# A change to a kernel

A Trainium2 kernel in raw Bass. Each change is traced through the code before it is run; then its result is given, and at the end why.

## The inputs

From the reference program:

~~~python
D_MODEL = 1024
BATCH = 1
SEQ = 256
DEPTH = 2
CHUNK = 64
N_A_LAYERS = DEPTH // 2
N_B_LAYERS = DEPTH - N_A_LAYERS
EPS = 1e-6
MA_HEADS = 8
MA_QK = 64
MA_V = D_MODEL // MA_HEADS
MA_CONV = 4
MA_QK_COLS = 2 * MA_HEADS * MA_QK
MA_PROJ = MA_QK_COLS + 2 * D_MODEL + 2 * MA_HEADS
SB_HEADS = 16
SB_DIM = D_MODEL // SB_HEADS
SB_BLOCK = 128
PEER_HEADS = 8
PEER_NKEYS = 128
PEER_EXPERTS = PEER_NKEYS * PEER_NKEYS
PEER_QDIM = 256
PEER_TOPK = 16
PEER_BLOCK = 128
N_EVEN = (DEPTH + 1) // 2
N_ODD = DEPTH // 2
DIFF_HEADS = 4
DIFF_QK_DIM = 64
DIFF_V_DIM = 2 * DIFF_QK_DIM
ATTN_Q_BLOCK = 128
MOBA_HEADS = 4
MOBA_HEAD_DIM = 128
MOBA_BLOCK = 256
MOBA_TOPK = 3
MOBA_Q_CHUNK = 64
DIFF_QK_W = DIFF_HEADS * 2 * DIFF_QK_DIM
DIFF_V_W = DIFF_HEADS * DIFF_V_DIM
MOBA_W = MOBA_HEADS * MOBA_HEAD_DIM
HY_IN_W = 2 * DIFF_QK_W + DIFF_V_W + 3 * MOBA_W
HY_MIX_W = DIFF_V_W + MOBA_W
GLA_HEADS = 4
GLA_K_W = D_MODEL // 2
GLA_V_W = D_MODEL
GLA_DK = GLA_K_W // GLA_HEADS
LN_EPS = 1e-5
def setup_inputs(seed=0):
    out = dict(first_inputs(seed))
    for name, value in second_inputs(seed + 1).items():
        if name != "x":
            out[name + "_2"] = value
    return out
def setup_inputs(seed=0):
    import zlib
    import numpy as np
    out = dict(_drawn_inputs(seed))
    spreads = {}
    factors = {'ada_b': 3.009,
     'norm_mix_g': 5.918,
     'norm_ffn_g': 4.028,
     'ma_hnorm_g': 7.322,
     'kv_ada_b': 8.0,
     'kv_norm_g': 7.892,
     'k_norm_g': 8.0,
     'sb_q_norm_g': 8.0,
     'diff_lambda_2': 2.998,
     'diff_subln_2': 30.19,
     'gla_b_gate_2': 8.0,
     'gla_norm_2': 26.594}
    for name, (base, spread) in spreads.items():
        noise = np.random.default_rng([zlib.crc32(name.encode()), seed]).standard_normal(out[name].shape)
        drawn = base * np.exp(spread * noise) if base else spread * noise
        out[name] = jnp.asarray(drawn.astype(out[name].dtype))
    for name, factor in factors.items():
        out[name] = (out[name] * factor).astype(out[name].dtype)
    return out
~~~

## The kernel

This version passes the check below. Parts that the changes do not touch are left out, as marked.

~~~python
import numpy as np
import concourse.bass as bass
from concourse import mybir
from concourse.alu_op_type import AluOpType as ALU
from contextlib import ExitStack
D = 1024
T = 256
TB = T // 128
RING = 4
SPLITS = 3
EPS = 1e-6
LN_EPS = 1e-5
# ... lines 13 to 19 left out
FIRST = {}
SPLIT_BEFORE, SPLIT_AT, SPLIT_TILES = {}, {}, []
N_TILES = 0
for _name, _n in TILES:
    FIRST[_name] = N_TILES
    if not _name.startswith("ada"):
        SPLIT_BEFORE[_name] = len(SPLIT_TILES)
        for _t in range(N_TILES, N_TILES + _n):
            SPLIT_AT[_t] = len(SPLIT_TILES)
# ... lines 29 to 32 left out
def build(nc, io, out):
# ... lines 34 to 40 left out
    with ctx:
        def sem(name):
            return ctx.enter_context(nc.semaphore(name))
# ... lines 44 to 57 left out
        mods = nc.dram_tensor("mods", (14, D), fp32, kind="Internal").ap()
# ... lines 59 to 61 left out
        rows = arena[:, 8 * T:8 * T + 3 * D].rearrange("p (r n) -> p r n", r=3)
        tok = arena[:, 8 * T + 3 * D:8 * T + 5 * D].rearrange("p (a n) -> p a n", a=TB)
        COMMON = 8 * T + 5 * D
        SHIFT, SCALE, GAIN = range(3)
        HIGH, REST = 0, 1
# ... lines 67 to 81 left out
        class Chain:
            def __init__(self, eng, name):
                self.eng, self.sem, self.n = eng, sem(name), 0
            def __call__(self, *instructions):
# ... lines 86 to 88 left out
                self.eng.wait_ge(self.sem, self.n)
# ... lines 90 to 99 left out
        mod_stored = sem("mod_stored")
        rows_in = sem("rows_in")
        gate_in = sem("gate_in")
        x_half = sem("x_first_half_ready")
        x_ready = sem("x_ready")
# ... lines 105 to 109 left out
        src_ready = sem("src_ready")
# ... lines 111 to 113 left out
        split_ready = sem("weight_split_ready")
# ... lines 115 to 124 left out
            for n, (s_part, m_part) in enumerate(order):
                mm = pe.matmul(out_, stationary(s_part), moving(m_part), start=start and n == 0, stop=stop and n == 2,
                               skip_group_check=True)
            return mm
        def split_w(t):
            return wsplit[:, SPLIT_AT[t] % SPLITS]
        def high_act(t):
            act.wait_ge(tile_full[t % RING], 16 * (t // RING + 1))
            if SPLIT_AT[t] >= SPLITS:
                act.wait_ge(tiles_used, SPLIT_TILES[SPLIT_AT[t] - SPLITS] + 1)
            act.activation(split_w(t)[:, HIGH, :], ring[:, t % RING, :], ACT.Copy).then_inc(high_ready, 1)
        def highs_act(t0, n):
# ... lines 137 to 142 stand in the diff
                pool.tensor_tensor(w[:, REST, :], ring[:, t % RING, :], w[:, HIGH, :].bitcast(fp32), ALU.subtract).then_inc(split_ready, 1)
        def lin_rows(t0, bank):
            for c in range(8):
                t = t0 + c
                pe.wait_ge(split_ready, SPLIT_AT[t] + 1)
                w = split_w(t)
                for tb in range(TB):
                    for half in range(2):
                        mm = passes(ps[:, bank + 2 * tb + half, :], lambda part: hTsplit[:, part, c, tb * 128:(tb + 1) * 128],
                                    lambda part: w[:, part, half * 512:(half + 1) * 512], c == 0, c == 7)
                mm.then_inc(tiles_used, 1)
        def lin_cols(t, dst):
            pe.wait_ge(split_ready, SPLIT_AT[t] + 1)
            w = split_w(t)
            for c in range(8):
                mm = passes(dst, lambda part: w[:, part, c * 128:(c + 1) * 128], lambda part: hTsplit[:, part, c, :], c == 0, c == 7)
# ... lines 159 to 161 left out
        def gate_w_act(src):
            act.activation(gate_w(HIGH), src, ACT.Copy).then_inc(gate_w_high, 1)
        def gate_w_dve(n, src):
            dve.wait_ge(gate_w_high, n + 1)
            dve.tensor_tensor(gate_w(REST), src, gate_w(HIGH).bitcast(fp32), ALU.subtract).then_inc(gate_w_ready, 1)
        X_TURNS = {9: 4, 13: 5, 14: 6, 16: 7}
        def src_count(n):
            return 2 * (n - sum(m < n for m in X_TURNS))
        def turn_pe(n, src):
            for g in range(4):
                tb, cg = divmod(g, 2)
                if cg == 0 and n in X_TURNS:
                    pe.wait_ge(x_ready if tb else x_half, X_TURNS[n])
                elif cg == 0:
                    pe.wait_ge(src_ready, src_count(n) + tb + 1)
                if g == 0 and n >= 1:
                    pe.wait_ge(turned_out, 4 * n)
                for q in range(4):
                    c = 4 * cg + q
                    mm = pe.transpose(ps[:, 4 + g, q * 128:(q + 1) * 128], src[:, tb, c * 128:(c + 1) * 128], ident[:])
                mm.then_inc(turned, 1)
        def turn_act(n, dst=hTsplit[:, HIGH]):
            for g in range(4):
                tb, cg = divmod(g, 2)
                act.wait_ge(turned, 4 * n + g + 1)
                act.activation(dst[:, 4 * cg:4 * cg + 4, tb * 128:(tb + 1) * 128],
                               ps[:, 4 + g, :].rearrange("p (q t) -> p q t", q=4), ACT.Copy).then_inc(turned_out, 1)
        def turn_rest_dve(n):
            for g in range(4):
                tb, cg = divmod(g, 2)
                part = lambda k: hTsplit[:, k, 4 * cg:4 * cg + 4, tb * 128:(tb + 1) * 128]
                dve.wait_ge(turned_out, 4 * n + g + 1)
                dve.tensor_tensor(part(REST), ps[:, 4 + g, :].rearrange("p (q t) -> p q t", q=4), part(HIGH).bitcast(fp32),
                                  ALU.subtract).then_inc(x_split_ready, 1)
# ... lines 196 to 203 left out
        def std_act(k, n, src, dst):
            act.wait_ge(var_ready, k + 1)
            act.activation(dst, src, ACT.Sqrt).then_inc(std_ready, 1)
        def rms_act(k, k_sq, junk):
            act.activation(stat[:, 8:9], ident[:, 0:1], ACT.Sqrt)
            for tb in range(TB):
                if k:
                    act.wait_ge(x_ready if tb else x_half, k)
                act.activation(junk[:, tb], x[:, tb], ACT.Square, accum_out=ss[:, tb:tb + 1]).then_inc(squares_ready, 1)
            std_act(k_sq, 2, var, std)
        def rms_dve(k, k_sq, arrived, count, scale, gain):
            dve.wait_ge(squares_ready, 2 * (k + 1))
            dve.tensor_scalar(var, ss, 1.0 / D, EPS, ALU.mult, ALU.add).then_inc(var_ready, 1)
            dve.wait_ge(arrived, count)
            scale_dve(scale, gain)
            dve.wait_ge(std_ready, k_sq + 1)
            after_dve(dve.reciprocal(rstd, std))
        def scale_dve(scale, gain):
            after_dve(dve.scalar_tensor_tensor(out=scale, in0=scale, scalar=1.0, in1=gain, op0=ALU.add, op1=ALU.mult))
        def modulate_dve(dst, shift, scale):
            for tb in range(TB):
                after_dve(dve.scalar_tensor_tensor(out=dst[:, tb], in0=x[:, tb], scalar=rstd[:, tb:tb + 1], in1=scale,
                                                   op0=ALU.mult, op1=ALU.mult))
                dve.tensor_tensor(dst[:, tb], dst[:, tb], shift, ALU.add).then_inc(src_ready, 1)
        def gated_residual_dve(k, gate, tmp, done_tiles):
            dve.wait_ge(tiles_used, done_tiles)
            dve.wait_ge(gate_in, 16 * (k + 1))
            for tb in range(TB):
                y = ps[:, 2 * tb:2 * tb + 2, :].rearrange("p a b -> p (a b)")
                after_dve(dve.tensor_tensor(tmp[:, tb], y, gate, ALU.mult))
                dve.tensor_tensor(x[:, tb], x[:, tb], tmp[:, tb], ALU.add).then_inc(x_ready if tb else x_half, 1)
        def ln_act(k):
            for tb in range(TB):
                act.wait_ge(ln_var, 2 * k + tb + 1)
                act.activation(std[:, tb:tb + 1], var[:, tb:tb + 1], ACT.Sqrt).then_inc(ln_std, 1)
# ... lines 239 to 245 stand in the diff
                after_dve(dve.scalar_tensor_tensor(out=x[:, tb], in0=x[:, tb], scalar=ALPHA, in1=y, op0=ALU.mult, op1=ALU.add))
                after_dve(dve.bn_stats(bn[:, tb, 0, :], x[:, tb, 0:512]), dve.bn_stats(bn[:, tb, 1, :], x[:, tb, 512:1024]))
                after_dve(dve.bn_aggr(agg[:, tb], bn[:, tb].rearrange("p a b -> p (a b)")))
                dve.tensor_scalar(var[:, tb:tb + 1], agg[:, tb, 1:2], LN_EPS, None, ALU.add).then_inc(ln_var, 1)
                after_dve(dve.scalar_tensor_tensor(out=x[:, tb], in0=x[:, tb], scalar=agg[:, tb, 0:1], in1=g, op0=ALU.subtract, op1=ALU.mult))
                dve.wait_ge(ln_std, 2 * k + tb + 1)
                after_dve(dve.reciprocal(rstd[:, tb:tb + 1], std[:, tb:tb + 1]))
                dve.scalar_tensor_tensor(out=x[:, tb], in0=x[:, tb], scalar=rstd[:, tb:tb + 1], in1=b,
                                         op0=ALU.mult, op1=ALU.add).then_inc(x_ready if tb else x_half, 1)
        c_col = stat[:, 64:72]
        silu_c = stat[:, 72:80]
        def ada_tile(t, c, bank, i=0):
# ... lines 258 to 262 left out
        def ada_row_pe(t0, bank, i=0):
            for c in range(8):
                ada_tile(t0 + c, c, bank, i)
        def ada_row_act(row, t0, bank, i=0):
            act.wait_ge(tiles_used, i * 16 + (t0 + 8))
            if row:
                act.wait_ge(mod_stored, i * 32 + 16 * row)
# ... lines 270 to 282 left out
                pe.wait_ge(mod_row_ready, i * 2 + (5 + b))
                ada_row_pe(FIRST["ada_d"] + 8 * b, 2 * (b % 2), i)
            with pe.Fori(0, 2) as i:
                row(0, i)
                row(1, i)
            row(4, 0)
        def ada_d_act():
            with act.Fori(0, 2) as i:
                for b in range(2):
                    ada_row_act(6 + b, FIRST["ada_d"] + 8 * b, 2 * b, i)
            ada_row_act(10, FIRST["ada_d"] + 32, 0)
        def ada_pool(first_row, n_rows):
# ... lines 295 to 312 stand in the diff
            pool.dma_start(dst, mods[row, :].partition_broadcast(128)).then_inc(gate_in, 16)
        PAIRS = 6
        def split_wait(before, p, i):
            pe.wait_ge(split_ready, i * (2 * PAIRS) + (before + p + 1))
        def dense_pe(t0, n, before, jbefore):
            def up(j, p, i, wait):
                split_wait(before, p, i)
                if wait:
                    pe.wait_ge(activated_ready, i * PAIRS + (jbefore + j - 2))
                w = wsplit[:, (before + p) % SPLITS]
                for c in range(8):
                    mm = passes(ps[:, 4 + j % 3, 0:T], lambda part: w[:, part, c * 128:(c + 1) * 128], lambda part: hTsplit[:, part, c, :],
# ... lines 325 to 346 left out
        def dense_act(t0, n, before, jbefore, func):
            def high(p, i):
                t = t0 + p
                act.wait_ge(tile_full[t % RING], i * (16 * 2 * PAIRS // RING) + 16 * (t // RING + 1))
                act.wait_ge(tiles_used, i * (2 * PAIRS) + (t0 + p - SPLITS + 1))
                act.activation(wsplit[:, (before + p) % SPLITS, HIGH, :], ring[:, t % RING, :], ACT.Copy).then_inc(high_ready, 1)
            def activate(j, p, i, wait):
                act.wait_ge(tiles_used, i * (2 * PAIRS) + (t0 + p + 1))
# ... lines 355 to 375 left out
        def dense_dve(t0, n, before, jbefore, factor):
            def rest(p, i):
                t = t0 + p
                dve.wait_ge(high_ready, i * (2 * PAIRS) + (before + p + 1))
                w = wsplit[:, (before + p) % SPLITS]
                dve.tensor_tensor(w[:, REST, :], ring[:, t % RING, :], w[:, HIGH, :].bitcast(fp32), ALU.subtract).then_inc(split_ready, 1)
# ... lines 382 to 385 left out
            def hidden_top(j, p, i, wait):
                dve.wait_ge(product_ready, i * PAIRS + (jbefore + j + 1))
                if wait:
                    dve.wait_ge(tiles_used, i * (2 * PAIRS) + (t0 + p + 1))
# ... lines 390 to 402 left out
            dve.wait_ge(split_ready, before + SPLITS)
# ... lines 404 to 427 left out
        ml_par, ml_gates, ml_fabs, ml_exp, ml_ln, ml_msum, ml_nm_ready = (sem("mlstm_" + s) for s in (
            "params_in", "gates_done", "f_abs_ready", "f_exp_ready", "f_ln_ready", "m_sum_ready", "exp_m_ready"))
# ... lines 430 to 435 left out
        def mlstm_pool():
# ... lines 437 to 439 left out
            for dst, src in ((ml_wg, io["ml_wg"]), (ml_bif, io["ml_bif"]), (ml_conv_w, io["ml_conv_w"]), (ml_mask, io["ml_mask"]),
                             (ml_sel, io["ml_sel"]), (ml_hnorm, io["ml_hnorm"].partition_broadcast(128))):
                pool.dma_start(dst, src).then_inc(ml_par, 16)
        def mlstm_pe():
# ... lines 444 to 462 left out
            for n, src in enumerate((ml_u, ml_nm)):
                for tb in range(TB):
                    at = 8 * (2 * n + tb)
                    mm = pe.transpose(ps[:, 0, at:at + 8], src[:, tb * 128:(tb + 1) * 128], ident[0:8, 0:8])
# ... lines 467 to 497 left out
        def mlstm_act():
# ... lines 499 to 503 left out
            turn_act(0)
            highs_act(ML_T, 3)
# ... lines 506 to 515 left out
            highs_act(ML_T + 11, 8)
# ... lines 517 to 520 left out
            highs_act(ML_T + 19, 5)
# ... lines 522 to 546 left out
            highs_act(FIRST["mlstm_out"], 3)
            std_act(1, 16, ml_stat[:, 1], ml_stat[:, 2])
            turn_act(1)
            highs_act(FIRST["mlstm_out"] + 3, 5)
        def mlstm_dve():
            rms_dve(0, 0, rows_in, 16 * 3, rows[:, SCALE], rows[:, GAIN])
            modulate_dve(tok, rows[:, SHIFT], rows[:, SCALE])
            dve.wait_ge(ml_par, 16 * 6)
            gate_w_dve(0, ml_wg)
            turn_rest_dve(0)
# ... lines 557 to 617 left out
            for tb in range(TB):
                r = ml_stat[:, 3, 8 * tb:8 * tb + 8].unsqueeze(2).broadcast_to([128, 8, 128])
                dve.tensor_tensor(ml_hh[:, tb], ml_hh[:, tb], r, ALU.mult).then_inc(src_ready, 1)
            turn_rest_dve(1)
# ... lines 622 to 639 left out
        (pr_par, pr_q_out, pr_scored, pr_s_out, pr_topped, pr_chosen, pr_exp_in, pr_exp, pr_cols_t, pr_cols_out, pr_onehots,
         pr_built, pr_routed, pr_staged, pr_onehots_j, pr_act_staged, pr_distance, pr_onehots_act) = (sem("peer_" + s) for s in (
             "params_in", "q_out", "scored", "scores_out", "topped", "chosen", "exp_in_ready", "exp_ready", "cols_turned",
             "cols_out", "onehots_ready", "routing_built", "routing_out", "places_staged", "onehots_j_ready", "places_staged_act", "distance_ready", "onehots_act_ready"))
        def peer_pool(l):
            pool.wait_ge(x_ready, 2 * l + 1)
# ... lines 646 to 649 left out
        def onehots_free(eng, l, a, i, first):
            if not first or a >= 4:
                eng.wait_ge(pr_built, i * 8 + (128 * l + a - 3))
# ... lines 653 to 669 left out
        def peer_gate_pool(l):
            pool.wait_ge(pr_built, 128 * (l + 1))
            load_gate(2 * l + 1, edge_b)
        def peer_pe(l, turn, tq, t0):
# ... lines 674 to 700 left out
            for n, src in enumerate((pr_sel[:, 0], pr_sel[:, 1], pr_g.rearrange("p a h k -> p a (h k)"))):
                for tb in range(TB):
                    at = 256 * (n % 2) + 128 * tb
                    mm = pe.transpose(ps[:, 6 + n // 2, at:at + 128], src[:, tb, :], ident[:])
# ... lines 705 to 724 left out
            dense_pe(t0, 128, SPLIT_BEFORE[f"peer{l}"], 128 * l)
        def peer_act(l, turn, k_sq, tq, t0):
            rms_act(2 * l + 1, k_sq, tok)
            highs_act(tq, 2)
            if l == 0:
                ada_row_act(5, FIRST["ada_c"], 4)
            turn_act(turn)
# ... lines 732 to 751 left out
            highs_act(t0, SPLITS)
# ... lines 753 to 774 left out
                act.wait_ge(pr_act_staged, i + (16 * l + 1))
                onehots_act(2, i, first)
                if not first:
                    routing_out(3, i, True)
                routing_out(0, i)
                onehots_act(7, i, first)
                routing_out(1, i)
                routing_out(2, i)
            act.wait_ge(pr_cols_out, 2 * (l + 1))
            turn(0, True)
            with act.Fori(1, 16) as i:
                turn(i, False)
# ... lines 787 to 793 stand in the diff
            def both(f):
                after_dve(*[f(tb) for tb in range(TB)])
            def top16(src, spare, val, idx):
                both(lambda tb: dve.max(val(tb)[:, 0:8], src(tb)))
                both(lambda tb: dve.max_index(idx(tb)[:, 0:8], val(tb)[:, 0:8], src(tb)))
                both(lambda tb: dve.match_replace(spare(tb), val(tb)[:, 0:8], src(tb), -3.0e38))
                both(lambda tb: dve.max(val(tb)[:, 8:16], spare(tb)))
                both(lambda tb: dve.max_index(idx(tb)[:, 8:16], val(tb)[:, 8:16], spare(tb)))
            for s in range(16):
                dve.wait_ge(pr_s_out, 16 * l + s + 1)
                top16(lambda tb: pr_s[:, s % 2, tb], lambda tb: pr_s2[:, tb], lambda tb: pr_val[:, tb, s], lambda tb: pr_idx[:, tb, s])
                dve.memset(stat[:, 253:254], 0.0).then_inc(pr_topped, 1)
# ... lines 806 to 833 left out
            dve.wait_ge(mod_stored, 16 * (14 if l else 11))
# ... lines 835 to 850 left out
                if isinstance(i, int):
                    return routing[:, :, j]
                return routing[:, :, bass.ds(i * PAIRS + j, 1)].rearrange("p t a -> p (t a)")
            dense_dve(t0, 128, SPLIT_BEFORE[f"peer{l}"], 128 * l, weights)
            gated_residual_dve(2 * l + 1, edge_b, tok, t0 + 256)
        sb = Place()
        sb_kvtok = sb(TB, D)
        sb_rows = sb(3, D)
        sb_kg, sb_qg, sb_neg, sb_bias, sb_tri, sb_one = sb(64), sb(64), sb(384), sb(384), sb(128), sb(128)
        sb_k, sb_q, sb_v, sb_sq = sb(TB, D), sb(TB, D), sb(TB, D), sb(TB, D)
        sb_kT, sb_qT = sb(8, T), sb(8, T)
        sb_abs, sb_sp, sb_lm, sb_ca, sb_a = sb(2, 384), sb(2, 384), sb(2, 384), sb(2, 384), sb(2, 384)
# ... lines 863 to 870 stand in the diff
            pool.wait_ge(x_ready, 2)
# ... lines 872 to 881 stand in the diff
            turn_pe(3, sb_kvtok)
            turned_split(3)
            lin_rows(SB_T, 0)
            lin_rows(SB_T + 8, 4)
            pe.wait_ge(sb_ev, 4)
            turn_pe(4, tok)
            ada_row_pe(FIRST["ada_f"], 0)
            pe.wait_ge(mod_row_ready, 13)
            turned_split(4)
            lin_rows(FIRST["sb_q"], 0)
            turn_pe(5, sb_k)
            turn_pe(6, sb_q)
            pe.wait_ge(sb_ev, 6)
            turned_all(6)
            pe.wait_ge(sb_par, 16 * 6)
# ... lines 897 to 899 left out
            def z(h):
                k, q = half(h)
                if h >= 2:
                    pe.wait_ge(sb_lm_r, h - 1)
                pe.matmul(ps[:, h % 2, 0:T], k[:, 0:128], q, start=True, stop=True)
                pe.matmul(ps[:, h % 2, T:384], k[:, 128:T], q[:, 128:T], start=True, stop=True).then_inc(sb_z, 1)
            def cumsum(h):
                k, q = half(h)
                pe.wait_ge(sb_lm_r, h + 1)
                if h >= 2:
                    pe.wait_ge(sb_ca_r, h - 1)
# ... lines 911 to 915 left out
                pe.matmul(o[:, T:384], sb_tri, lm[:, T:384], start=False, stop=True).then_inc(sb_cum, 1)
            def values(h):
                pe.wait_ge(sb_a_r, h + 1)
# ... lines 919 to 922 left out
                pe.matmul(ps[:, 6 + b, at:at + 64], a[:, T:384], v[:, 1], start=False, stop=True).then_inc(sb_pv, 1)
# ... lines 924 to 926 left out
                if g < 7:
                    z(2 * g + 2)
                    z(2 * g + 3)
                cumsum(2 * g)
                cumsum(2 * g + 1)
                for h in (2 * g - 2, 2 * g - 1):
                    if h >= 0:
                        values(h)
            values(14)
            values(15)
            turn_pe(7, sb_out)
            turned_split(7)
# ... lines 939 to 944 stand in the diff
            highs_act(SB_T + 2, 9)
            def out_of_psum(dst, bank, used):
                act.wait_ge(tiles_used, used)
                for tb in range(TB):
                    act.activation(dst[:, tb], ps[:, bank + 2 * tb:bank + 2 * tb + 2, :].rearrange("p a b -> p (a b)"), ACT.Copy).then_inc(sb_ev, 1)
            out_of_psum(sb_k, 0, SB_T + 8)
            highs_act(SB_T + 11, 5)
            out_of_psum(sb_v, 4, SB_T + 16)
            turn_act(4)
            highs_act(FIRST["sb_q"], 2)
            ada_row_act(12, FIRST["ada_f"], 0)
            highs_act(FIRST["sb_q"] + 2, 6)
            out_of_psum(sb_q, 0, FIRST["sb_q"] + 8)
            std_act(4, 64, sb_stat[:, 1], sb_stat[:, 2])
            turn_act(5, sb_kT)
            turn_act(6, sb_qT)
            def softplus(heads):
                for h in heads:
                    act.wait_ge(sb_z, h + 1)
                    if h >= 2:
                        act.wait_ge(sb_lm_r, h - 1)
                    act.activation(sb_abs[:, h % 2], ps[:, h % 2, 0:384], ACT.Abs).then_inc(sb_az, 1)
                for h in heads:
                    act.wait_ge(sb_az, h + 1)
                    act.activation(sb_abs[:, h % 2], sb_abs[:, h % 2], ACT.Exp, scale=-1.0).then_inc(sb_exp, 1)
                for h in heads:
                    act.wait_ge(sb_exp, h + 1)
                    act.activation(sb_abs[:, h % 2], sb_abs[:, h % 2], ACT.Ln, bias=1.0).then_inc(sb_l, 1)
            def part(h):
                act.wait_ge(sb_ca_r, h + 1)
                if h >= 2:
                    act.wait_ge(sb_pv, h - 1)
                act.activation(sb_a[:, h % 2], sb_ca[:, h % 2], ACT.Exp).then_inc(sb_a_r, 1)
            for g in range(8):
                softplus((2 * g, 2 * g + 1))
                for h in (2 * g - 2, 2 * g - 1):
                    if h >= 0:
                        part(h)
            part(14)
            part(15)
            highs_act(FIRST["sb_out"], 3)
            act.wait_ge(sb_pv, 16)
            for tb in range(TB):
                act.activation(sb_out[:, tb], ps[:, 4 + 2 * tb:6 + 2 * tb, :].rearrange("p a b -> p (a b)"), ACT.Copy).then_inc(src_ready, 1)
            turn_act(7)
            highs_act(FIRST["sb_out"] + 3, 5)
# ... lines 991 to 997 stand in the diff
            dve.wait_ge(sb_par, 16 * 6)
            after_dve(dve.tensor_scalar(sb_qg, sb_qg, 0.125, None, ALU.mult))
            for n, (src, seen) in enumerate(((sb_k, 0), (sb_q, 4))):
                for tb in range(TB):
                    dve.wait_ge(sb_ev, seen + tb + 1)
                    after_dve(dve.tensor_tensor(sb_sq[:, tb], src[:, tb], src[:, tb], ALU.mult))
                    after_dve(dve.tensor_reduce(sb_stat[:, 0, 32 * n + 16 * tb:32 * n + 16 * tb + 16],
                                                sb_sq[:, tb].rearrange("p (h v) -> p h v", h=16), AX.X, ALU.add))
                if n == 0:
                    turn_rest_dve(4)
            dve.tensor_scalar(sb_stat[:, 1], sb_stat[:, 0], 1.0 / 64, EPS, ALU.mult, ALU.add).then_inc(var_ready, 1)
            dve.wait_ge(std_ready, 5)
            after_dve(dve.reciprocal(sb_stat[:, 3], sb_stat[:, 2]))
            for n, (src, gain) in enumerate(((sb_k, sb_kg), (sb_q, sb_qg))):
                for tb in range(TB):
                    v = src[:, tb].rearrange("p (h v) -> p h v", h=16)
                    r = sb_stat[:, 3, 32 * n + 16 * tb:32 * n + 16 * tb + 16].unsqueeze(2).broadcast_to([128, 16, 64])
                    after_dve(dve.tensor_tensor(v, v, r, ALU.mult))
                    dve.tensor_tensor(v, v, gain.unsqueeze(1).broadcast_to([128, 16, 64]), ALU.mult).then_inc(src_ready, 1)
            def log1m(h):
                dve.wait_ge(sb_l, h + 1)
                after_dve(dve.scalar_tensor_tensor(out=sb_sp[:, h % 2], in0=ps[:, h % 2, 0:384], scalar=0.0, in1=sb_abs[:, h % 2],
                                                   op0=ALU.max, op1=ALU.add))
                if h >= 2:
                    dve.wait_ge(sb_cum, h - 1)
                dve.tensor_tensor(sb_lm[:, h % 2], sb_sp[:, h % 2], sb_neg, ALU.mult).then_inc(sb_lm_r, 1)
            def log_part(h):
                dve.wait_ge(sb_cum, h + 1)
                if h >= 2:
                    dve.wait_ge(sb_a_r, h - 1)
                dve.scalar_tensor_tensor(out=sb_ca[:, h % 2], in0=ps[:, 2 + h % 2, 0:384], scalar=0.0, in1=sb_bias,
                                         op0=ALU.min, op1=ALU.add).then_inc(sb_ca_r, 1)
# ... lines 1030 to 1034 left out
            turn_rest_dve(7)
            gated_residual_dve(2, sb_gate, tok, FIRST["sb_out"] + 8)
# ... lines 1037 to 1040 left out
        hy_cd, hy_sd, hy_cm, hy_sm = hy(TB, 32), hy(TB, 32), hy(TB, 64), hy(TB, 64)
        hy_mask, hy_subln, hy_lam = hy(384), hy(128), hy(4, 64)
        hy_lp, hy_l2 = hy(2, 64), hy(8)
        hy_s, hy_p, hy_w, hy_wT = hy(4, 384), hy(4, 384), hy(2, 384), hy(2, 384)
        hy_u = hy(2, 384)
        hy_nm, hy_sum, hy_r = hy(4, 4), hy(4, 2), hy(4, 2)
        hy_o, hy_sq = hy(TB, D), hy(TB, 512)
        hy_stat = hy(4, TB * 4)
        (hy_par, hy_ev, hy_lam_in, hy_lam_r, hy_sc, hy_nm_r, hy_p_r, hy_w_r, hy_t_d, hy_t_r, hy_pv, hy_o_r, hy_r_r) = (sem("hy_" + s) for s in (
            "params_in", "proj_out", "lambda_in", "lambda_exp", "scores_done", "neg_max_ready", "p_ready", "w_ready", "w_turned",
            "w_turned_out", "pv_done", "o_ready", "rsum_ready"))
        HY_T = FIRST["hy"]
# ... lines 1053 to 1064 stand in the diff
            lin_rows(HY_T, 0)
            lin_rows(HY_T + 8, 4)
            pe.wait_ge(hy_ev, 2)
            lin_rows(HY_T + 16, 0)
            pe.wait_ge(hy_ev, 6)
            turn_pe(10, hy_ropd)
            turn_pe(11, hy_ropm)
            turned_all(11)
            def scores(u):
                kind, h, n = UNITS[u]
                for m in range(n):
                    i = MAP_AT[u, m]
# ... lines 1077 to 1103 left out
            scores(0)
            scores(1)
            for u in range(8):
                if u < 6:
                    scores(u + 2)
                turn(u)
                if u:
                    values(u - 1)
            values(7)
            turn_pe(12, hy_o)
            turned_split(12)
            lin_rows(HY_T + 24, 0)
# ... lines 1116 to 1121 stand in the diff
                act.wait_ge(tiles_used, HY_T + 8 * n + 8)
                for tb in range(TB):
                    bank = 4 * (n % 2) + 2 * tb
                    act.activation(hy_h[:, tb, D * n:D * n + D], ps[:, bank:bank + 2, :].rearrange("p a b -> p (a b)"), ACT.Copy).then_inc(hy_ev, 1)
            turn_act(10, hy_qkT[:, 0:8])
            turn_act(11, hy_qkT[:, 8:16])
            act.wait_ge(hy_lam_in, 1)
            act.activation(hy_l2[:, 2:4], hy_l2[:, 0:2], ACT.Exp).then_inc(hy_lam_r, 1)
            def soft(u):
                kind, h, n = UNITS[u]
                scale = 64 ** -0.5 if kind == "d" else 128 ** -0.5
                for m in range(n):
# ... lines 1134 to 1167 left out
            highs_act(HY_T + 24, 3)
            turn_act(12)
            highs_act(HY_T + 27, 5)
            highs_act(FIRST["mlp0"], SPLITS)
            ln_act(0)
        def hy_dve():
            turn_rest_dve(9)
            dve.wait_ge(hy_par, 16 * 7)
# ... lines 1176 to 1179 left out
            def rope(src, dst, cos, sin, n, half):
                v = src.rearrange("p (n a f) -> p n a f", n=n, a=2)
                o = dst.rearrange("p (n a f) -> p n a f", n=n, a=2)
# ... lines 1183 to 1190 left out
            for tb in range(TB):
                last = rope(hy_h[:, tb, 0:1024], hy_ropd[:, tb], hy_cd[:, tb], hy_sd[:, tb], 16, 32)
                last.then_inc(src_ready, 1)
                dve.wait_ge(src_ready, src_count(10) + tb + 1)
            dve.wait_ge(hy_ev, 6)
            for tb in range(TB):
                last = rope(hy_h[:, tb, 1536:2560], hy_ropm[:, tb], hy_cm[:, tb], hy_sm[:, tb], 8, 64)
                last.then_inc(src_ready, 1)
                dve.wait_ge(src_ready, src_count(11) + tb + 1)
# ... lines 1200 to 1247 left out
            for tb in range(TB):
                o = hy_o[:, tb, 0:512].rearrange("p (h v) -> p h v", h=4)
                after_dve(dve.tensor_tensor(o, o, hy_stat[:, 3, 4 * tb:4 * tb + 4].unsqueeze(2).broadcast_to([128, 4, 128]), ALU.mult))
                dve.tensor_tensor(o, o, hy_subln.unsqueeze(1).broadcast_to([128, 4, 128]), ALU.mult).then_inc(src_ready, 1)
            turn_rest_dve(12)
            layer_norm_dve(0, HY_T + 32, rows[:, 0], rows[:, 1])
        def ln_pool(k, dst):
            pool.wait_ge(x_ready, 4 + k)
            for r, name in enumerate(("ln_mix_g", "ln_mix_b") if k % 2 == 0 else ("ln_ffn_g", "ln_ffn_b")):
                pool.dma_start(dst[:, r, :], io[name][k // 2, :].partition_broadcast(128)).then_inc(rows_in, 16)
# ... lines 1258 to 1261 left out
        def mlp_act(n, turn):
            turn_act(turn)
            dense_act(FIRST[f"mlp{n}"], 32, SPLIT_BEFORE[f"mlp{n}"], 256 + 32 * n, ACT.Relu)
            ln_act(2 * n + 1)
        def mlp_dve(n, turn):
            turn_rest_dve(turn)
            dense_dve(FIRST[f"mlp{n}"], 32, SPLIT_BEFORE[f"mlp{n}"], 256 + 32 * n, lambda j, i: activated[:, j % 3, :])
            layer_norm_dve(2 * n + 1, FIRST[f"mlp{n}"] + 64, rows[:, 0], rows[:, 1])
# ... lines 1270 to 1279 left out
        gl_ln_rows = gl_qd[:, 0:2]
        gl_pd, gl_po = gl(2, T), gl(2, 128)
        gl_o = gl(TB, D)
        gl_stat = gl(4, TB * 4)
        (gl_par, gl_one_set, gl_low_d, gl_low_r, gl_gd, gl_abs, gl_exp, gl_ln, gl_qk, gl_vr, gl_dec, gl_zeroed, gl_e, gl_qk_r, gl_att, gl_off, gl_p_r,
         gl_pv, gl_o_r) = (sem("gla_" + s) for s in (
             "params_in", "ones_set", "low_done", "low_out", "gate_done", "abs_ready", "exp_ready", "ln_ready", "qk_out", "v_r_out",
             "b_diff_ready", "decayed_zeroed", "decay_ready", "decayed_ready", "att_done", "off_out", "p_ready", "pv_done", "o_out"))
        GL_T = FIRST["gla"]
        def gla_zero_pool():
            pool.memset(gl_qd, 0.0).then_inc(gl_zeroed, 1)
            pool.memset(gl_kd, 0.0).then_inc(gl_zeroed, 1)
# ... lines 1292 to 1300 stand in the diff
            pe.wait_ge(gl_par, 16 * 5)
            pe.wait_ge(gate_w_ready, 2)
            for c in range(8):
                mm = passes(ps[0:16, 6, 0:T], lambda part: gate_w(part)[:, c, :], lambda part: hTsplit[:, part, c, :], c == 0, c == 7)
            mm.then_inc(gl_low_d, 1)
            for c in range(8):
                if c >= 2:
                    pe.wait_ge(gl_qk, c - 1)
                lin_cols(GL_T + c, ps[:, 4 + c % 2, 0:T])
                if c < 4:
                    pe.wait_ge(gl_low_r, 1)
                    if c >= 1:
                        pe.wait_ge(gl_abs, c)
                    pe.matmul(ps[:, 7, 0:T], gl_wu[:, c * 128:(c + 1) * 128], gl_low, start=True, stop=True).then_inc(gl_gd, 1)
            lin_rows(GL_T + 8, 0)
            pe.wait_ge(gl_qk, 8)
            pe.wait_ge(gl_abs, 4)
            lin_rows(GL_T + 16, 4)
            pe.wait_ge(gl_vr, 4)
            def head(lvl, src, h, lo):
                return src[:, lvl, h * T + lo:h * T + lo + 128]
# ... lines 1322 to 1338 left out
                    pe.wait_ge(gl_o_r, 2 * (h - 1))
                v, o = gl_v[:, :, 256 * h:256 * h + 256], ps[:, 6 + h % 2, :]
                pe.matmul(o[:, 0:256], gl_pd[:, h % 2, 0:128], v[:, 0], start=True, stop=True)
                pe.matmul(o[:, 256:512], gl_po[:, h % 2], v[:, 0], start=True, stop=False)
                pe.matmul(o[:, 256:512], gl_pd[:, h % 2, 128:T], v[:, 1], start=False, stop=True).then_inc(gl_pv, 1)
            pe.wait_ge(gl_qk_r, GLA_LEVELS)
            scores(0)
            for h in range(4):
                if h < 3:
                    scores(h + 1)
                values(h)
            turn_pe(15, gl_o)
# ... lines 1351 to 1360 stand in the diff
            for c in range(8):
                act.wait_ge(tiles_used, GL_T + c + 1)
                dst = gl_q[:, c, :] if c < 4 else gl_k[:, c - 4, :]
                act.activation(dst, ps[:, 4 + c % 2, 0:T], ACT.Copy, scale=128 ** -0.5 if c < 4 else 1.0).then_inc(gl_qk, 1)
                high_act(GL_T + c + 3)
                if c < 4:
                    act.wait_ge(gl_abs, c + 1)
                    act.activation(gl_l[:, c % 2], gl_l[:, c % 2], ACT.Exp, scale=-1.0).then_inc(gl_exp, 1)
                    act.wait_ge(gl_exp, c + 1)
                    act.activation(gl_l[:, c % 2], gl_l[:, c % 2], ACT.Ln, bias=1.0).then_inc(gl_ln, 1)
            for lvl in range(GLA_LEVELS):
                act.wait_ge(gl_dec, lvl + 1)
                d = gl_d[:, lvl % 2]
                act.activation(d, d, ACT.Exp).then_inc(gl_e, 1)
                high_act(GL_T + 11 + lvl)
            act.wait_ge(tiles_used, GL_T + 16)
            for tb in range(TB):
                act.activation(gl_v[:, tb], ps[:, 2 * tb:2 * tb + 2, :].rearrange("p a b -> p (a b)"), ACT.Copy).then_inc(gl_vr, 1)
            highs_act(GL_T + 19, 5)
            act.wait_ge(tiles_used, GL_T + 24)
# ... lines 1381 to 1388 left out
                act.wait_ge(gl_pv, h + 1)
                for tb in range(TB):
                    act.activation(gl_o[:, tb, 256 * h:256 * h + 256], ps[:, 6 + h % 2, 256 * tb:256 * tb + 256], ACT.Copy).then_inc(gl_o_r, 1)
            off(0)
            for h in range(4):
                if h < 3:
                    off(h + 1)
                outs(h)
            highs_act(GL_T + 24, 3)
            std_act(7, 8, gl_stat[:, 1], gl_stat[:, 2])
            turn_act(15)
            highs_act(GL_T + 27, 5)
# ... lines 1401 to 1410 stand in the diff
                dve.scalar_tensor_tensor(out=gl_l[:, h % 2], in0=gl_g[:, h % 2], scalar=-1.0, in1=gl_g[:, h % 2], op0=ALU.mult, op1=ALU.max).then_inc(gl_abs, 1)
            def running(h):
                dve.wait_ge(gl_ln, h + 1)
                g = gl_g[:, h % 2]
                after_dve(dve.scalar_tensor_tensor(out=g, in0=g, scalar=0.0, in1=gl_l[:, h % 2], op0=ALU.min, op1=ALU.subtract))
                after_dve(dve.tensor_scalar(g, g, 1.0 / 16, None, ALU.mult))
                after_dve(dve.tensor_tensor_scan(gl_b[:, h, :], gl_one, g, 0.0, ALU.mult, ALU.add))
            for h in range(4):
                logits(h)
                running(h)
            flat_b = gl_b.rearrange("p h t -> p (h t)")
            def halves(lvl, v):
# ... lines 1423 to 1467 left out
            for tb in range(TB):
                o = gl_o[:, tb].rearrange("p (h v) -> p h v", h=4)
                dve.tensor_tensor(o, o, gl_stat[:, 3, 4 * tb:4 * tb + 4].unsqueeze(2).broadcast_to([128, 4, 256]), ALU.mult).then_inc(src_ready, 1)
            turn_rest_dve(15)
            layer_norm_dve(2, GL_T + 32, gl_ln_rows[:, 0], gl_ln_rows[:, 1])
        block = ctx.enter_context(nc.Block())
        @block.sync
        def _(eng):
            eng.dma_start(x[:], io["x"]).then_inc(x_in, 16)
            eng.dma_start(c_col, io["c"]).then_inc(c_in, 16)
            for s in range(RING):
                eng.dma_start(ring[:, s, :], io["stream"][s]).then_inc(tile_full[s], 16)
            for name, n in TILES:
                t0 = FIRST[name]
                free, before = (split_ready, SPLIT_BEFORE[name]) if name in SPLIT_BEFORE else (tiles_used, t0)
                with eng.Fori(0, n // RING - (name == TILES[-1][0])) as i:
                    for s in range(RING):
                        eng.wait_ge(free, i * RING + (before + s + 1))
                        eng.dma_start(ring[:, s, :], io["stream"][bass.ds(i * RING + (t0 + RING + s), 1), :, :].rearrange("a p n -> p (a n)")).then_inc(tile_full[s], 16)
            for tb in range(TB):
                eng.wait_ge(x_ready if tb else x_half, 8)
                eng.dma_start(out.rearrange("b (a p) n -> p (b a) n", p=128)[:, tb], x[:, tb]).then_inc(out_done, 16)
            eng.wait_ge(out_done, 16 * TB)
        @block.gpsimd
        def _(eng):
            eng.dma_start(mods, io["ada_bias"]).then_inc(bias_in, 16)
            eng.dma_start(ident[:], io["ident"]).then_inc(consts_in, 16)
            eng.dma_start(iota[:], io["iota"]).then_inc(consts_in, 16)
            mlstm_pool()
            eng.wait_ge(bias_in, 16)
            ada_pool(0, 2)
            load_rows(0)
            ada_pool(2, 1)
            rests_pool(ML_T, 24)
            ada_pool(3, 2)
            load_gate(0, ml_gate)
            load_rows(1)
            rests_pool(FIRST["mlstm_out"], 8)
            peer_pool(0)
            rests_pool(FIRST["peer0q"], 2)
            ada_pool(5, 1)
            rests_pool(FIRST["peer0q"] + 2, 14)
            ada_pool(6, 5)
            rests_pool(FIRST["peer0"], SPLITS)
# ... lines 1512 to 1523 stand in the diff
            load_rows(3)
            rests_pool(FIRST["sb_out"], 8)
            peer_pool(1)
            rests_pool(FIRST["peer1q"], 16)
            ada_pool(13, 1)
# ... lines 1529 to 1537 stand in the diff
            gla_pool()
            rests_pool(GL_T, 24)
            eng.wait_ge(gl_att, 4)
            ln_pool(2, gl_ln_rows)
            rests_pool(GL_T + 24, 8)
            rests_pool(FIRST["mlp1"], SPLITS)
            ln_pool(3, rows)
            eng.wait_ge(mod_stored, 16 * 14)
        @block.tensor
        def _(eng):
            eng.wait_ge(consts_in, 32)
            eng.wait_ge(silu_c_ready, 1)
# ... lines 1550 to 1552 left out
            eng.wait_ge(mod_row_ready, 3)
# ... lines 1554 to 1562 left out
        def _(eng):
            eng.wait_ge(c_in, 16)
            eng.activation(silu_c, c_col, ACT.Silu).then_inc(silu_c_ready, 1)
            eng.wait_ge(x_in, 16)
            eng.wait_ge(consts_in, 32)
# ... lines 1568 to 1576 left out
        def _(eng):
            eng.wait_ge(consts_in, 32)
            eng.wait_ge(x_in, 16)
# ... lines 1580 to 1675 left out
~~~

## The check

Each version is built for the chip and then run in the instruction-level simulator with its race detector on. The run must end, and the outputs must be finite and agree with the reference within bounds. A version can fail by a data race, a semaphore race, a deadlock, NaN or inf, wrong values, a read of memory that it has not written, or a refusal by the build. The simulator fills memory that was never written with NaN and refuses most reads of bytes that still belong to an earlier tile. The race detector takes semaphore waits and drains, with what follows from them, as order. Queue order serves between TensorE's matmuls and transposes, except in the row-tile case below; on another engine it does not order a compute instruction's write after an earlier compute instruction's read, whatever the distance. It also counts as data races, when nothing orders them, two engines on one PSUM bank and 32-partition quadrant, reads included; two matmuls from different row tiles of one tiling mode into one bank and quadrant; and two Pool instructions in which different Q7 cores both read or both write the same 16 partitions, the cores being counted from each operand's start partition. A wait on an engine's compute instruction covers its earlier compute instructions. Most reads of SBUF or PSUM bytes last written under another tensor's name are refused, padding included.

## Change 1, to the kernel above

~~~diff
--- before.py
+++ after.py
@@ -137,6 +137,8 @@
             for t in range(t0, t0 + n):
                 high_act(t)
         def rests_pool(t0, n):
+            if SPLIT_AT[t0]:
+                pool.wait_ge(split_ready, SPLIT_AT[t0])
             for t in range(t0, t0 + n):
                 pool.wait_ge(high_ready, SPLIT_AT[t] + 1)
                 w = split_w(t)
@@ -239,7 +241,7 @@
         def layer_norm_dve(k, done_tiles, g, b):
             bn = stat[:, 16:40].rearrange("p (a b c) -> p a b c", a=2, b=2)
             agg = stat[:, 40:44].rearrange("p (a b) -> p a b", a=2)
-            dve.wait_ge(rows_in, 16 * (12 + 2 * (k + 1)))
+            dve.wait_ge(rows_in, 16 * (9 + 2 * (k + 1)))
             dve.wait_ge(tiles_used, done_tiles)
             for tb in range(TB):
                 y = ps[:, 2 * tb:2 * tb + 2, :].rearrange("p a b -> p (a b)")
@@ -295,18 +297,18 @@
             with pool.Fori(0, n_rows) as i:
                 pool.wait_ge(mod_row_ready, i + (first_row + 1))
                 pool.dma_start(mods[bass.ds(i + first_row, 1), :], mod_row, accum_op=ALU.add).then_inc(mod_stored, 16)
-        def load_rows(k):
+        def load_rows(k, eng=pool, arrived=rows_in):
             layer, second = divmod(k, 2)
             base = SHIFT_ROW[k]
             if k == 2:
-                pool.wait_ge(x_ready, k)
+                eng.wait_ge(x_ready, k)
             elif k:
-                pool.wait_ge(src_ready, src_count(0 if k == 1 else 4) + 2)
+                eng.wait_ge(src_ready, src_count(0 if k == 1 else 4) + 2)
             for r in range(2):
-                pool.wait_ge(mod_stored, 16 * (base + r + 1))
-                pool.dma_start(rows[:, r, :], mods[base + r, :].partition_broadcast(128)).then_inc(rows_in, 16)
+                eng.wait_ge(mod_stored, 16 * (base + r + 1))
+                eng.dma_start(rows[:, r, :], mods[base + r, :].partition_broadcast(128)).then_inc(arrived, 16)
             gain = io["norm_ffn_g" if second else "norm_mix_g"]
-            pool.dma_start(rows[:, GAIN, :], gain[layer, :].partition_broadcast(128)).then_inc(rows_in, 16)
+            eng.dma_start(rows[:, GAIN, :], gain[layer, :].partition_broadcast(128)).then_inc(arrived, 16)
         def load_gate(k, dst):
             row = GATE_ROW[k]
             pool.wait_ge(mod_stored, 16 * (row + 1))
@@ -787,7 +789,7 @@
             routing_out(3, 15)
             dense_act(t0, 128, SPLIT_BEFORE[f"peer{l}"], 128 * l, ACT.Gelu)
         def peer_dve(l, k_sq, t0):
-            rms_dve(2 * l + 1, k_sq, rows_in, 16 * (12 if l else 6), rows[:, SCALE], rows[:, GAIN])
+            rms_dve(2 * l + 1, k_sq, rows_in, 16 * (9 if l else 6), rows[:, SCALE], rows[:, GAIN])
             modulate_dve(tok, rows[:, SHIFT], rows[:, SCALE])
             turn_rest_dve(8 if l else 2)
             dve.wait_ge(pr_par, 32 * (l + 1))
@@ -863,8 +865,8 @@
         sb_stat = sb(4, 64)
         sb_out = sb_sq
         sb_gate = sb(D)
-        (sb_par, sb_rows_in, sb_ev, sb_z, sb_az, sb_exp, sb_l, sb_lm_r, sb_cum, sb_ca_r, sb_a_r, sb_pv, sb_o_r) = (sem("sb_" + s) for s in (
-            "params_in", "kv_rows_in", "kvq_out", "z_done", "abs_ready", "exp_ready", "ln_ready", "log1m_ready", "cumsum_done",
+        (sb_par, sb_rows_in, sb_h_rows_in, sb_ev, sb_z, sb_az, sb_exp, sb_l, sb_lm_r, sb_cum, sb_ca_r, sb_a_r, sb_pv, sb_o_r) = (sem("sb_" + s) for s in (
+            "params_in", "kv_rows_in", "h_rows_in", "kvq_out", "z_done", "abs_ready", "exp_ready", "ln_ready", "log1m_ready", "cumsum_done",
             "log_a_ready", "a_ready", "pv_done", "o_out"))
         SB_T = FIRST["sb"]
         def sb_rows_pool():
@@ -872,10 +874,10 @@
             for r in range(2):
                 pool.dma_start(sb_rows[:, r, :], mods[KV_ROW + r, :].partition_broadcast(128)).then_inc(sb_rows_in, 16)
             pool.dma_start(sb_rows[:, 2, :], io["kv_norm_g"].partition_broadcast(128)).then_inc(sb_rows_in, 16)
-        def sb_pool():
+        def sb_params_act():
             for dst, src in ((sb_kg, io["k_norm_g"].partition_broadcast(128)), (sb_qg, io["sb_q_norm_g"].partition_broadcast(128)),
                              (sb_neg, io["sb_neg"]), (sb_bias, io["sb_bias"]), (sb_tri, io["sb_tri"]), (sb_one, io["ones"])):
-                pool.dma_start(dst, src).then_inc(sb_par, 16)
+                act.dma_start(dst, src).then_inc(sb_par, 16)
         def sb_pe():
             ada_row_pe(FIRST["ada_e"], 4)
             pe.wait_ge(mod_row_ready, 12)
@@ -939,6 +941,8 @@
             lin_rows(FIRST["sb_out"], 0)
         def sb_act():
             rms_act(2, 3, tok)
+            load_rows(2, act, sb_h_rows_in)
+            sb_params_act()
             highs_act(SB_T, 2)
             ada_row_act(11, FIRST["ada_e"], 4)
             turn_act(3)
@@ -991,7 +995,7 @@
         def sb_dve():
             rms_dve(2, 3, sb_rows_in, 16 * 3, sb_rows[:, 1], sb_rows[:, 2])
             modulate_dve(sb_kvtok, sb_rows[:, 0], sb_rows[:, 1])
-            dve.wait_ge(rows_in, 16 * 9)
+            dve.wait_ge(sb_h_rows_in, 16 * 3)
             scale_dve(rows[:, SCALE], rows[:, GAIN])
             modulate_dve(tok, rows[:, SHIFT], rows[:, SCALE])
             turn_rest_dve(3)
@@ -1053,12 +1057,12 @@
         UNITS = [("d", h, 2) for h in range(4)] + [("m", h, 1) for h in range(4)]
         MAPS = [(u, m) for u, (_, _, n) in enumerate(UNITS) for m in range(n)]
         MAP_AT = {um: i for i, um in enumerate(MAPS)}
-        def hy_pool():
-            pool.wait_ge(x_ready, 4)
+        def hy_params_act():
+            act.wait_ge(x_ready, 4)
             for dst, src in ((hy_cd, io["cos_d"]), (hy_sd, io["sin_d"]), (hy_cm, io["cos_m"]), (hy_sm, io["sin_m"]), (hy_mask, io["hy_mask"]),
                              (hy_subln, io["diff_subln"].partition_broadcast(128)),
                              (hy_lam.rearrange("p a b -> p (a b)"), io["diff_lambda"].partition_broadcast(128))):
-                pool.dma_start(dst, src).then_inc(hy_par, 16)
+                act.dma_start(dst, src).then_inc(hy_par, 16)
         def hy_pe():
             turn_pe(9, x)
             turned_split(9)
@@ -1116,6 +1120,7 @@
         def hy_act():
             highs_act(HY_T, 2)
             turn_act(9)
+            hy_params_act()
             highs_act(HY_T + 2, 1)
             for n in range(3):
                 highs_act(HY_T + 8 * n + 3, 8 if n < 2 else 5)
@@ -1292,9 +1297,11 @@
         def gla_pool():
             pool.wait_ge(x_ready, 6)
             pool.memset(gl_one, 1.0).then_inc(gl_one_set, 1)
+        def gla_params_act():
+            act.wait_ge(x_ready, 6)
             for dst, src in ((gl_wl, io["gla_low"]), (gl_wu, io["gla_up"]), (gl_bg, io["gla_bg"]), (gl_mask, io["gla_mask"]),
                              (gl_norm, io["gla_norm"].partition_broadcast(128))):
-                pool.dma_start(dst, src).then_inc(gl_par, 16)
+                act.dma_start(dst, src).then_inc(gl_par, 16)
         def gla_pe():
             turn_pe(14, x)
             turned_split(14)
@@ -1351,10 +1358,11 @@
             turned_split(15)
             lin_rows(GL_T + 24, 0)
         def gla_act():
+            highs_act(GL_T, 2)
+            gla_params_act()
+            turn_act(14)
             act.wait_ge(gl_par, 16 * 5)
             gate_w_act(gl_wl)
-            highs_act(GL_T, 2)
-            turn_act(14)
             high_act(GL_T + 2)
             act.wait_ge(gl_low_d, 1)
             act.activation(gl_low, ps[0:16, 6, 0:T], ACT.Copy).then_inc(gl_low_r, 1)
@@ -1401,10 +1409,10 @@
             highs_act(FIRST["mlp1"], SPLITS)
             ln_act(2)
         def gla_dve():
+            turn_rest_dve(14)
             dve.wait_ge(gl_par, 16 * 5)
             dve.wait_ge(gl_one_set, 1)
             gate_w_dve(1, gl_wl)
-            turn_rest_dve(14)
             def logits(h):
                 dve.wait_ge(gl_gd, h + 1)
                 after_dve(dve.tensor_scalar(gl_g[:, h % 2], ps[:, 7, 0:T], gl_bg[:, h:h + 1], None, ALU.add))
@@ -1512,12 +1520,10 @@
             onehots_pool(0)
             peer_gate_pool(0)
             sb_rows_pool()
-            load_rows(2)
-            sb_pool()
-            load_gate(2, sb_gate)
             rests_pool(SB_T, 2)
             ada_pool(11, 1)
             rests_pool(SB_T + 2, 14)
+            load_gate(2, sb_gate)
             rests_pool(FIRST["sb_q"], 2)
             ada_pool(12, 1)
             rests_pool(FIRST["sb_q"] + 2, 6)
@@ -1529,9 +1535,9 @@
             rests_pool(FIRST["peer1"], SPLITS)
             onehots_pool(1)
             peer_gate_pool(1)
+            rests_pool(HY_T, 8)
             ln_pool(0, rows)
-            hy_pool()
-            rests_pool(HY_T, 32)
+            rests_pool(HY_T + 8, 24)
             rests_pool(FIRST["mlp0"], SPLITS)
             ln_pool(1, rows)
             gla_zero_pool()
~~~

### Trace

1. Hunks in order.
- `rests_pool` gains a wait on `split_ready` at `SPLIT_AT[t0]`.
- `layer_norm_dve`: `rows_in` base 12 becomes 9.
- `load_rows` takes `eng` and `arrived`.
- `peer_dve`: 12 becomes 9 for l=1.
- A new semaphore `sb_h_rows_in`.
- `sb_pool` becomes `sb_params_act`; `sb_act` issues `load_rows(2, act, sb_h_rows_in)` and the parameters after `rms_act`.
- `sb_dve` waits `sb_h_rows_in` 48.
- `hy_pool` becomes `hy_params_act`, issued after `turn_act(9)`.
- `gla_pool` is split; in `gla_act`, `highs_act(GL_T, 2)` and `turn_act(14)` come before the `gl_par` wait.
- `gla_dve` runs `turn_rest_dve(14)` first.
- Pool program: `load_rows(2)` and `sb_pool` go, `load_gate(2)` moves behind 16 rests, `rests_pool(HY_T, 8)` precedes `ln_pool(0, rows)`.

2. `rests_pool`. Can the new wait block for ever? For t0 = ML_T the value is 0 and the `if` skips it. For ML_T's followers the count is Pool's own earlier increments. For SB_T it is every split up to the end of peer0: Pool's three, then those of DVE's `rest`. Each of those increments precedes PE's use of its tile, and none depends on a later rest of Pool. It also makes DVE's increments precede Pool's, so no later `split_ready` threshold can be met by a mix of the two engines out of order. For HY_T and GL_T the same holds behind peer1 and mlp0. The following `high_ready` wait is unchanged.

3. `rows_in` recount. `load_rows(0)` gives 3 DMAs, `load_rows(1)` 6, `load_rows(3)` now 9. `rms_dve(0,…)` waits 3, peer0 waits 6, peer1 waits 9. `ln_pool(0)` makes 11, and k=0 waits 9+2=11; k=1 waits 13; k=2 waits 15 from `ln_pool(2, gl_ln_rows)`; k=3 waits 17. All agree. Are batches mixed? `load_rows(3)` waits `src_ready` of turn 4, after DVE passed 6; `ln_pool(0)` waits `x_ready` 4, after DVE passed 9.

4. `load_rows` signature. The defaults `pool` and `rows_in` are evaluated at the def. `rows_in = sem("rows_in")` stands above; `pool`'s binding lies in left-out lines, though the other engine names are used in the same manner.

5. `load_rows(2, act, …)`. Does `rows` still have a reader? `eng.wait_ge(x_ready, k)` with k=2 is reached after `gated_residual_dve(1)`, and DVE's peer0 reads of `rows` are earlier on that engine, so the wait covers them. `mod_stored` 16*(base+r+1): formerly Pool passed these waits before issuing row 11, so the value is at most 176, and `ada_pool(6, 5)` supplies rows 6 to 10 during peer0. ACT wrote those `mod_row`s itself, earlier in its own program, so no cycle forms. Could a later row's increments fill an earlier threshold? `ada_row_act` has `act.wait_ge(mod_stored, i * 32 + 16 * row)`, which serialises the accumulating DMAs, row 11 included.

6. Can the ACT DMA of `rows` collide with `load_rows(3)` on the Pool queue? That one waits `src_count(4)+2`. X_TURNS has no member below 4, so the value is 10: the second tile of the `tok` modulation. DVE waited `sb_h_rows_in` 48 before it, so both the earlier write and the reads are ordered. The Trainium skill's DMA page says that the full completion count is what shows landed data; 3 DMAs × 16 = 48 is that count.

7. Does ACT's position deadlock sb? `rms_act(2, 3, tok)` ends with `std_act`, which waits `var_ready`; DVE produces it before waiting `sb_rows_in`. Then ACT issues its DMAs, whose conditions are already met. DVE modulates `sb_kvtok`, waits 48, and goes on. `highs_act(SB_T, 2)` follows without a new dependence.

8. `sb_params_act` writes `sb_kg` to `sb_one`, in bytes that peer0 may have used. Formerly `sb_rows_pool` had waited `x_ready` 2 on Pool; on ACT both `rms_act` and `load_rows(2)` wait it. Do Pool's peer0 one-hots escape that wait? `onehots_free` and `pr_built` show that PE consumes them, and the residual waits `tiles_used` from PE, so their completion is inherited. `edge_b`'s DMA was awaited through `gate_in`. Readers wait `sb_par` 96 = 6×16, on PE and on DVE.

9. Are these DMAs legal from ACT? The skill's DMA page restricts casts and accumulates to GpSimd. These are plain copies with a broadcast source; the only accumulating one, in `ada_pool`, stays on Pool. The dtype declarations of `arena` and `io` are left out; `gl_wl` is used without a bitcast beside a `.bitcast(fp32)` operand, which indicates fp32 on the SBUF side.

10. `load_gate(2, sb_gate)` moved. Before it Pool runs `ada_pool(11, 1)`, needing `mod_row_ready` 12 from `ada_row_act(11, …)`, which needs `ada_row_pe(FIRST["ada_e"], 4)`, first in `sb_pe`. Then 14 rests, driven by k/v products that never read `sb_gate`. Its first reader is `gated_residual_dve(2, …)` with `gate_in` 48, after turn 7. Pool waited `x_ready` 2 earlier, so the overwrite is ordered; row 11's accumulate touches another row of `mods`. No cycle.

11. hy. `hy_params_act` waits `x_ready` 4; `turn_pe(9, x)` had waited `X_TURNS[9]` = 4, so ACT does not stall there. DVE does `turn_rest_dve(9)` and then waits `hy_par` 112 = 7×16, after ACT's issue. `rests_pool(HY_T, 8)` before `ln_pool(0)`: ACT supplies highs 0–1, then 2, then 3–10; PE frees slots by `lin_rows(HY_T, 0)`, which needs turn 9 only. Pool reaches `ln_pool(0)` with `x_ready` 4 long met, and `rows` is needed only by `layer_norm_dve(0)`.

12. gla. `highs_act(GL_T, 2)` now runs before the `x_ready` 6 wait. Slots? `high_act` waits `tiles_used` for split SPLIT_AT-3, so PE has finished each reused slot, and DVE's REST of that slot preceded PE. `gla_params_act` then waits `x_ready` 6: LN1's result, whose `ln_std` ACT gave before. DVE had waited on that `ln_act`, so ACT's older accesses to those bytes are covered too.

13. `turn_act(14)` precedes `gate_w_act`. PE's `turned_split(14)` needs `x_split_ready`, now first in `gla_dve`; PE then waits `gl_par` 80 and `gate_w_ready` 2. DVE's `gate_w_dve(1)` waits `gate_w_high` 2 from ACT. Chain ACT, DVE, PE; nothing points back. `gate_w`'s place is left out. Could it share a `wsplit` slot now filled earlier? Both orders place `gate_w_act` beside live highs, and its source order against the mlstm read is far apart; no printed line shows a sharing. `gl_one` stays on Pool, awaited through `gl_one_set`.

14. Weighing. No count is off and no moved DMA lost its wait. The riskiest new access is ACT's overwrite of `rows` in sb, closed by `eng.wait_ge(x_ready, k)` ahead of it and `dve.wait_ge(sb_h_rows_in, 16 * 3)` after it. The remaining risk lies in unprinted dtypes and in `gate_w`'s place. The forecast is that the version passes.

Verdict before the run: it passes the check (chance of passing: 88 in 100).

### Result

The version passed the check.

## Why change 1 passed

A near version failed with a semaphore race:

~~~text
SemaphoreRace: Pool (I-1490) increments semaphore 127:weight_split_ready from 608 to 609 and is not ordered after SP (I-14739)'s wait for it >= 607, which can be met by DVE (I-13521) (incremented it to 607) and also by this update: on hardware the wait may pass after either.
~~~

From that version to this one:

~~~diff
--- before.py
+++ after.py
@@ -138,4 +138,6 @@
                 high_act(t)
         def rests_pool(t0, n):
+            if SPLIT_AT[t0]:
+                pool.wait_ge(split_ready, SPLIT_AT[t0])
             for t in range(t0, t0 + n):
                 pool.wait_ge(high_ready, SPLIT_AT[t] + 1)
~~~

The riskiest place is the boundary between peer1 and hy on `split_ready`, which DVE and Pool both increment. The printed tile counts sum to 24+8+16+256+16+8+8+16+256 = 608, so the message's 608 to 609 is Pool's first rest of `rests_pool(HY_T, 8)`. SP's wait for 607 is peer1's refill `i * RING + (before + s + 1)` with before 352, i 63, s 2.

Without the added lines Pool waits there only for `high_ready` 609. ACT gives that after `tiles_used` shows split 605 consumed, so only 606 increments are known done. DVE's increments to 607 and 608 may still be open, and Pool's could meet SP's wait in their place: the message's case. `peer_gate_pool(1)` waits `pr_built`, which does not cover them.

In the kernel before the change, `ln_pool(0, rows)` stood before the hy rests and its `pool.wait_ge(x_ready, 4 + k)` came after all of DVE's peer1 splits. The move took that away; `pool.wait_ge(split_ready, SPLIT_AT[t0])`, here 608, restores the order. The rule, from the message and the repair: an increment that could also meet a wait must be ordered after that wait or after the increments it needs. SB_T and GL_T still have `x_ready` 2 and 6 ahead of them.

On a chip. No chip run of this version is shown, and a pass in the simulator leaves that open.

The trace in hindsight. Step 2 decided it: the new wait "makes DVE's increments precede Pool's, so no later `split_ready` threshold can be met by a mix". That is the near version's fault. Step 11 walked through the hy reorder without noting that it removed the `x_ready` 4 wait ahead of the hy rests, and step 14 named the `rows` overwrite as the riskiest access instead. Step 9 gives all the moved copies a broadcast source, while `sb_neg`, `hy_cd` and `gl_wl`, among others, are copied without `partition_broadcast`. The recounts hold: `rows_in` 9, 11, 13, 15, 17; src_count(4)+2 = 10; `hy_par` 112; `gl_par` 80; `gate_in` 48. Steps 2, 5, 10 and 13 lean on left-out lines: `TILES`, `SHIFT_ROW`, `GATE_ROW`, `turned_split` and the place of `gate_w`. The pass settles in the simulator the doubts about dtypes and about `gate_w` sharing bytes.

To carry over. When a block that increments a semaphore shared by two engines moves ahead of another block, check whether that other block's wait ordered the two engines' increments, and count which increments the remaining waits prove done.
